# A change to a kernel

A Trainium2 kernel in Tile. Each change is traced through the code before it is run; then its result is given, and at the end why.

## The inputs

From the reference program:

~~~python
D_MODEL = 1024
BATCH = 1
SEQ = 512
DEPTH = 1
HEAD_DIM = 64
D_MIX = D_MODEL
N_HEADS_A = (D_MIX // 2) // HEAD_DIM
N_KV_A = 2
N_HEADS_B = (D_MIX // 2) // HEAD_DIM
DILATED_CONFIGS = ((128, 1), (512, 4), (2048, 16))
Q_BLOCK = 128
GRID_W = 64
ROPE_THETA = 10000.0
D_FF = 2816
EPS = 1e-6
NEG_INF = -1e30
A_Q = N_HEADS_A * HEAD_DIM
A_KV = N_KV_A * HEAD_DIM
B_QKV = N_HEADS_B * HEAD_DIM
QKV_COLS = A_Q + 2 * A_KV + 3 * B_QKV
QKV_SPLITS = (A_Q, A_Q + A_KV, A_Q + 2 * A_KV, A_Q + 2 * A_KV + B_QKV, A_Q + 2 * A_KV + 2 * B_QKV)
DEPTH_2 = 2
A_HEADS = 4
A_QK_DIM = 64
A_V_DIM = 2 * A_QK_DIM
A_QK_COLS = A_HEADS * 2 * A_QK_DIM
A_WIDTH = A_HEADS * A_V_DIM
ROPE_THETA_2 = 500000.0
ROPE_DIM = A_QK_DIM // 4
NEG_INF_2 = -1e30
C_WIDTH = 512
CONV_WIDTH = 3
R_HEADS = 4
R_QK_DIM = 64
R_V_DIM = 2 * R_QK_DIM
R_QK_COLS = R_HEADS * R_QK_DIM
R_WIDTH = R_HEADS * R_V_DIM
R_CHUNK = 128
RET_THETA = 10000.0
N_BRANCH = 3
BRANCH_WIDTH = 512
IN_COLS = sum(SPLIT_SIZES)
def setup_inputs(seed=0):
    out = dict(first_inputs(seed))
    for name, value in second_inputs(seed + 1).items():
        if name != "x":
            out[name + "_2"] = value
    return out
def setup_inputs(seed=0):
    import zlib
    import numpy as np
    out = dict(_drawn_inputs(seed))
    spreads = {}
    factors = {'ffn1_post_g': 3.504,
     'mix_post_g': 3.168,
     'q_norm_g': 6.005,
     'k_norm_g': 5.891,
     'ffn2_pre_g': 5.113,
     'ffn2_post_g': 6.965,
     'norm_g_2': 6.168,
     'attn_lambda_2': 2.84,
     'attn_subln_g_2': 200.0,
     'final_norm_g_2': 158.902}
    for name, (base, spread) in spreads.items():
        noise = np.random.default_rng([zlib.crc32(name.encode()), seed]).standard_normal(out[name].shape)
        drawn = base * np.exp(spread * noise) if base else spread * noise
        out[name] = __import__('jax').numpy.asarray(drawn.astype(out[name].dtype))
    for name, factor in factors.items():
        out[name] = (out[name] * factor).astype(out[name].dtype)
    return out
~~~

## The kernel

This version passes the check below. Parts that the changes do not touch are left out, as marked.

~~~python
import math
from collections import deque
from contextlib import ExitStack
import numpy as np
import concourse.bass as bass
import concourse.tile as tile
from concourse import mybir
from concourse.masks import make_identity
from concourse._compat import with_exitstack
F32 = mybir.dt.float32
F32R = mybir.dt.float32r
AF = mybir.ActivationFunctionType
ALU = mybir.AluOpType
AX = mybir.AxisListType
P = 128
T = 512
NT = T // P
D = 1024
KT = D // P
D_FF = 2816
FT = D_FF // P
EPS = 1e-6
LANES = {"a": 1, "r": 2}
BEHIND = {"a": 4000.0, "r": 2000.0}
SLACK = 0.0
POOL = 1
EAGER = 1000.0
STEPS = {"a": 2, "r": 3}
N_SLOTS = 71
N_PIECES = 2672
UNIT = 8
RAW_BUFS = 4
HL_BUFS = 5
FETCH_LEAD = 5
SPLIT_LEAD = 2
BIG = 1e30
VEC = {}
N_VEC = 0
# ... lines 39 to 46 left out
TABLES = ["ax_cos", "ax_sin", "rb_cos", "rb_sin", "df_cos", "df_sin", "rt_cos", "rt_sin",
          "causal", "decay0", "decay1", "decay2", "decay3"]
PERM = np.r_[0:16, 32:48, 16:32, 48:64]
class Clock:
    HOP = 110.0
    def __init__(self):
        self.t = {"pe": 0.0, "act": 0.0, "dve": 0.0, "pool": 0.0, "sp": 0.0}
        self.dma = 0.0
        self.written = {}
        self.used = {}
        self.table = None
    @staticmethod
    def span(ap):
        if ap.shape[0] == 1 or len(ap.ap) < 2:
            return 0, 1 << 30
        pitch = ap.ap[0][0]
        lo = ap.offset % pitch if pitch else 0
        return lo, lo + 1 + sum(s * (n - 1) for s, n in list(ap.ap)[1:])
    def ready(self, *aps):
        t = 0.0
        for ap in aps:
            lo, hi = self.span(ap)
            for a, b, end in self.written.get(ap.name, ()):
                if a < hi and lo < b:
                    t = max(t, end)
        return t
    def alloc(self, name, old):
        self.used[name] = self.used.get(old, 0.0)
        self.written.pop(old, None)
# ... lines 76 to 95 left out
        psum = any(str(i.space) == bass.MemoryType.PSUM for i in ins)
# ... lines 97 to 105 left out
    def note(self, eng, fn, args, kw):
# ... lines 107 to 130 left out
        end = t + self.cost(eng, fn, outs[0], ins, kw)
# ... lines 132 to 140 left out
        for o in outs:
            self.finish(o, end)
    def finish(self, out, end):
        lo, hi = self.span(out)
        w = self.written.setdefault(out.name, [])
        w[:] = [e for e in w if not (lo <= e[0] and e[1] <= hi)]
        w.append((lo, hi, end))
class Engine:
    def __init__(self, engine, name, clock):
        self._engine, self._name, self._clock = engine, name, clock
    def __getattr__(self, fn):
        f = getattr(self._engine, fn)
        if not callable(f):
            return f
        def call(*args, **kw):
            r = f(*args, **kw)
            self._clock.note(self._name, fn, args, kw)
            return r
        return call
class Engines:
    def __init__(self, nc, clock):
        self.tensor = Engine(nc.tensor, "pe", clock)
        self.vector = Engine(nc.vector, "dve", clock)
        self.scalar = Engine(nc.scalar, "act", clock)
        self.gpsimd = Engine(nc.gpsimd, "pool", clock)
        self.sync = Engine(nc.sync, "sp", clock)
class Core:
    def __init__(self, ctx, tc, wpack, xT, vecs, tables, dilated, outT):
        self.tc, self.clock = tc, Clock()
        self.nc = Engines(tc.nc, self.clock)
        self.on = {}
        self.wpack, self.xT, self.vecs_d, self.tables_d = wpack, xT, vecs, tables
        self.dilated_d, self.outT = dilated, outT
        self.wpool = ctx.enter_context(tc.tile_pool(name="weights", bufs=1))
        self.pool = ctx.enter_context(tc.tile_pool(name="slots", bufs=1))
        self.cpool = ctx.enter_context(tc.tile_pool(name="consts", bufs=1))
        self.small = ctx.enter_context(tc.tile_pool(name="small", bufs=6))
        self.psum = ctx.enter_context(tc.tile_pool(name="psum", bufs=1, space=bass.MemoryType.PSUM))
# ... lines 179 to 191 left out
        self.sb = [3, 4]
        self.si = 0
    def nm(self, s):
        self.uid += 1
        return f"{s}_{self.uid}"
    def slot(self, dtype=F32, name="s"):
        assert self.free_slots, "no slot left"
        i = self.free_slots.popleft()
        self.low = min(self.low, len(self.free_slots))
        t = self.seen(f"s{i}", self.pool.tile([P, T], dtype, tag=f"s{i}", name=self.nm(name)))
        self.slot_of[id(t)] = (i, t)
        return t
    def free(self, *ts):
        for t in ts:
            i, _ = self.slot_of.pop(id(t))
            self.free_slots.append(i)
    def cols(self, n, name="c"):
        return self.small.tile([P, n], F32, tag=f"c{n}", name=self.nm(name))
    def keep(self, n, name):
        return self.small.tile([P, n], F32, tag="keep_" + name, bufs=2, name=self.nm(name))
    def bank(self, i, name="b"):
        return self.seen(f"b{i}", self.psum.tile([P, T], F32, tag=f"b{i}", name=self.nm(name)))
    def seen(self, tag, t):
        self.clock.alloc(t.name, self.on.get(tag))
        self.on[tag] = t.name
        return t
    def gnext(self):
        self.gi += 1
        return self.gb[(self.gi - 1) % len(self.gb)]
    def gbank(self):
        return self.bank(self.gnext(), "g")
    def scores_banks(self, n):
        self.si += n
        return [self.sb[(self.si - n + i) % len(self.sb)] for i in range(n)]
    def vec(self, name, k=0, n=1):
        c = VEC[name] + k
        return self.vecs[:, c : c + n]
    def _fetch(self):
        u = self.fetched
        raw = self.seen(f"wr{u % RAW_BUFS}", self.wpool.tile([P, UNIT * P], F32, tag=f"wr{u % RAW_BUFS}", name=f"wr_{u}"))
        if u == 0:
            h = UNIT * P // 4
            for i in range(4):
                self.nc.sync.dma_start(out=raw[:, i * h : (i + 1) * h], in_=self.wpack[u][:, i * h : (i + 1) * h])
        else:
            self.nc.sync.dma_start(out=raw, in_=self.wpack[u])
        self.raw[u] = raw
        self.fetched += 1
    def split_eng(self, u):
        if u >= N_PIECES // UNIT - 3:
            return self.nc.vector
        return self.nc.gpsimd if u < self.pool_until else self.light(1200.0)
    def _split(self, eng=None):
# ... lines 245 to 247 left out
        h = self.seen(f"wh{u % HL_BUFS}", self.wpool.tile([P, UNIT * P], F32R, tag=f"wh{u % HL_BUFS}", name=f"wh_{u}"))
        l = self.seen(f"wl{u % HL_BUFS}", self.wpool.tile([P, UNIT * P], F32R, tag=f"wl{u % HL_BUFS}", name=f"wl_{u}"))
# ... lines 250 to 262 left out
        units = N_PIECES // UNIT
# ... lines 264 to 271 left out
    def add_bg(self, q, gen):
        self.queues[q].append([gen, None])
    def step(self, q, i=0):
        queue = self.queues[q]
        e = queue[i]
        try:
            e[1] = next(e[0])
        except StopIteration:
            del queue[i]
# ... lines 281 to 301 left out
    def tick(self, n=1):
        for q in ("a", "r"):
            for _ in range(n * STEPS[q]):
                i = self.can(q)
                if i is None:
                    break
                self.step(q, i)
    def drain(self, until=None):
        while (self.queues["a"] or self.queues["r"]) and not (until and until()):
# ... lines 311 to 316 left out
            if not moved:
# ... lines 318 to 321 left out
                else:
                    self.step("a")
    def mm3(self, ps, wh, wl, xh, xl, start, stop):
        mm = self.nc.tensor.matmul
        mm(ps, wh, xh, start=start, stop=False)
        mm(ps, wh, xl, start=False, stop=False)
        mm(ps, wl, xh, start=False, stop=stop)
    def gemm(self, ps, xs, descs, hooks=()):
        n = len(descs)
        for k in range(n):
            if k in hooks:
                hooks[k]()
            wh, wl = self.pieces([descs[k]])
            xh, xl = xs[k]
            self.mm3(ps, wh, wl, xh, xl, k == 0, k == n - 1)
            if k % 2 == 1:
                self.tick()
    def gemm_k_outer(self, pss, xs, desc, n, prep=None):
        for k in range(n):
            if prep is not None:
                prep(k)
            for j, ps in enumerate(pss):
                wh, wl = self.pieces([desc(j, k)])
                xh, xl = xs[k]
                self.mm3(ps, wh, wl, xh, xl, k == 0, k == n - 1)
            self.tick(2)
    def gemm_tok(self, xs, desc):
        pss = [self.gbank() for _ in range(NT)]
        n = len(xs)
        for k in range(n):
            wh, wl = self.pieces([desc(j, k) for j in range(4)])
            xh, xl = xs[k]
            for j in range(NT):
                s = slice(j * P, (j + 1) * P)
                self.mm3(pss[j], xh[:, s], xl[:, s], wh, wl, k == 0, k == n - 1)
            self.tick(2)
        return pss
    def copy(self, dst, src):
        t = self.clock.t
        if t["act"] <= t["dve"] + 120.0:
            self.nc.scalar.copy(dst, src)
        else:
            self.nc.vector.tensor_copy(dst, src)
    def scaled_col(self, ps, col, name):
        t = self.slot(F32, name)
        if self.clock.t["act"] <= self.clock.t["dve"]:
            self.nc.scalar.activation(t, ps, AF.Copy, scale=col)
        else:
            self.nc.vector.tensor_scalar(t, ps, col, None, ALU.mult)
        return t
    def light(self, extra):
        t = self.clock.t
        return self.nc.gpsimd if POOL and t["pool"] + extra < t["dve"] else self.nc.vector
    def hl(self, src, col=None, hname="h"):
        h, l = self.slot(F32R, hname), self.slot(F32R, hname + "l")
        if col is None:
            self.nc.scalar.copy(h, src)
            self.nc.vector.tensor_sub(l, src, h.bitcast(F32))
        else:
            self.nc.scalar.activation(h, src, AF.Copy, scale=col)
            self.nc.vector.scalar_tensor_tensor(l, src, col, h.bitcast(F32), ALU.mult, ALU.subtract)
        return h, l
    def scaled(self, ps, rbc, name="e"):
        t = self.slot(F32, name)
        self.nc.vector.tensor_mul(t, ps, rbc)
        return t
    def pow_cols(self, ps, n, scale):
        ms = self.cols(n, "ms")
        self.nc.vector.tensor_scalar(ms, ps, scale, EPS, ALU.mult, ALU.add)
        r = self.cols(n, "r")
        self.nc.gpsimd.tensor_tensor(r, ms, self.neghalf[:, 0:n], ALU.pow)
        return r
    def stat_cols(self, parts, bank, scale, js=range(NT)):
        ps = self.bank(bank, "stat")
        for i, j in enumerate(js):
            for n, p in enumerate(parts):
                self.nc.tensor.matmul(ps[:, i : i + 1], p[:, j * P : (j + 1) * P], self.ones,
                                      start=n == 0, stop=n == len(parts) - 1)
        return self.pow_cols(ps[:, 0 : len(js)], len(js), scale)
    def bcast(self, r, bank, js=range(NT)):
        ps = self.bank(bank, "bc")
        for i, j in enumerate(js):
            self.nc.tensor.transpose(ps[:, j * P : (j + 1) * P], r[:, i : i + 1].to_broadcast([P, P]), self.ident)
        return ps
    def widen(self, r):
        wide = self.slot(F32, "wide")
        self.nc.scalar.copy(wide.rearrange("p (j c n) -> p j c n", j=NT, c=2), r.unsqueeze(3).to_broadcast([P, NT, 2, 64]))
        return wide
    def start_norm(self):
        self.nparts = []
        self.ncount = 0
    def add_square(self, src, eng=None):
        sq = self.slot(F32, "sq")
        self.nc.scalar.activation(sq, src, AF.Square)
        self.ncount += 1
        if self.ncount == 1:
            self.nparts.append(sq)
        else:
            a = self.nparts[0]
            (eng or self.nc.vector).tensor_add(a, a, sq)
            self.free(sq)
    def end_norm(self, bank):
        r = self.stat_cols(self.nparts, bank, 1.0 / D)
        self.free(*self.nparts)
        return r
# ... lines 427 to 439 left out
        sqs = [self.slot(F32, "sq") for _ in range(split)]
# ... lines 441 to 443 left out
        def evac(i, ps, hs):
            d = KT - split + i
            nc.scalar.activation(sqs[i][:, hs], ps[:, hs], AF.Square)
            nc.scalar.activation(fs[d][:, hs], ps[:, hs], AF.Copy, scale=g(d))
            nc.vector.tensor_add(acc[:, hs], acc[:, hs], sqs[i][:, hs])
# ... lines 449 to 452 left out
        def mul(i):
            if i < len(items):
                h, k = items[i]
                nc.vector.tensor_mul(fs[k][:, halves[h]], fs[k][:, halves[h]], rps[h][:, halves[h]])
# ... lines 457 to 470 left out
        def low(i):
            h, k = items[i]
            hs = halves[h]
            xh, xl = self.xg[k]
            nc.vector.scalar_tensor_tensor(xl[:, hs], self.x[k][:, hs], self.vec(next_g, k), xh[:, hs].bitcast(F32),
                                           ALU.mult, ALU.subtract)
        done = [0]
        def item(i):
            while done[0] <= min(i, len(items) - 1):
                j = done[0]
                if j == 0:
                    mul(0)
                    add(0)
                    mul(1)
                add(j + 1)
                mul(j + 2)
                low(j)
                done[0] += 1
# ... lines 489 to 509 left out
        def stat_b():
            rps["r"] = self.stat_cols(parts, 7, 1.0 / D, (2, 3))
            self.free(*parts, *sqs)
        def bcast_b():
            rps[1] = self.bcast(rps["r"], 4, (2, 3))
# ... lines 515 to 524 left out
            def prep(k):
                self.xg.append(self.hl(self.x[k], self.vec(gname, k), "xg"))
                if k > 0:
                    self.add_square(self.x[k - 1], nc.gpsimd)
                if k % 2 == 1:
                    self.split_cap += 1
                    self._split()
# ... lines 532 to 559 left out
    def entered(self):
        r = self.end_norm(7)
        self.rcol = self.keep(NT, "rcol")
        self.nc.vector.tensor_copy(self.rcol, r)
    def entered2(self):
        ps = self.bcast(self.rcol, 6)
        self.rbc = self.slot(F32, "rbc")
        self.nc.scalar.copy(self.rbc, ps)
    def leave(self):
        for h, l in self.xg:
            self.free(h, l)
        self.xg = None
        self.free(self.rbc)
        self.rbc = None
    def ffn(self, p, next_g):
# ... lines 575 to 577 left out
        waiting = deque()
        def load(g, u):
            t = self.scaled(g, self.rbc, "t")
            nc.scalar.activation(t, t, AF.Silu)
            waiting.append((t, self.scaled(u, self.rbc, "u")))
        def act():
            if waiting:
                t, v = waiting.popleft()
                nc.vector.tensor_mul(v, v, t)
                self.free(t)
                gs.append(self.hl(v, None, "g"))
                self.free(v)
        def first():
            load(pss[0], pss[1])
            load(pss[2], pss[3])
# ... lines 593 to 622 left out
    def load_table(self, name):
        t = self.slot(F32, name)
        self.nc.sync.dma_start(out=t, in_=self.tables_d[TABLES.index(name)])
        return t
    def transposed(self, src, bank, name):
        ps = self.bank(bank, name)
        for j in range(NT):
            s = slice(j * P, (j + 1) * P)
            self.nc.tensor.transpose(ps[:, s], src[:, s], self.ident)
        return ps
    def pipeline(self, work):
        last = max(i + lag for i, (_, stages) in enumerate(work) for _, lag in stages)
        at = [[] for _ in range(last + 1)]
        for i, (u, stages) in enumerate(work):
            for n, (fn, lag) in enumerate(stages):
                at[i + lag].append((n, fn, u))
        for step in at:
            for _, fn, u in sorted(step, key=lambda e: e[0]):
                yield from fn(u)
    def attention(self, pairs, out):
        nc = self.nc
        rows = (slice(0, 64), slice(64, 128))
        units = [(p, qt) for p in range(len(pairs)) for qt in range(NT)]
        ps_of, pt_of, l_of, v_of, rl_of, o_of = {}, {}, {}, {}, {}, {}
        def scores(u):
            p, qt = u
            yield lambda: pairs[p]["ready"]()
            q, k, bias = pairs[p]["q"](), pairs[p]["k"](), pairs[p]["bias"]
            if qt == 0:
                l_of[p] = self.cols(2 * NT, "l")
            qs = slice(qt * P, (qt + 1) * P)
            sb = self.scores_banks(2)
            yield [*q, *k], sb
            ss = [self.bank(b, "sc") for b in sb]
            for i, (a, b) in enumerate(((0, 0), (0, 1), (1, 0))):
                for c in range(2):
                    nc.tensor.matmul(ss[c], q[a][rows[c], qs], k[b][rows[c], :], start=i == 0, stop=i == 2)
            for c in range(2):
                m = self.cols(1, "m")
                t = self.slot(F32, "p")
                lc = l_of[p][:, 2 * qt + c : 2 * qt + c + 1]
                if bias is None:
                    nc.vector.tensor_reduce(m, ss[c], AX.X, ALU.max, negate=True)
                    nc.scalar.activation(t, ss[c], AF.Exp, bias=m, accum_out=lc)
                else:
                    b = bias[:, (3 - qt) * P : (3 - qt) * P + T]
                    nc.vector.tensor_tensor_reduce(t, ss[c], b, 1.0, 3.0e38, ALU.add, ALU.min, m)
                    nc.scalar.activation(t, t, AF.Exp, bias=m, scale=-1.0, accum_out=lc)
                ps_of[p, qt, c] = t
            yield
        def turn(u):
            p, qt = u
            for c in range(2):
                t = ps_of.pop((p, qt, c))
                yield [t], (5 + c,)
                tp = self.transposed(t, 5 + c, "pt")
                self.free(t)
                pt = self.slot(F32, "pT")
                self.copy(pt, tp)
                pt_of[p, qt, c] = pt
            yield
        def pv(u):
            p, qt = u
            pts = [pt_of.pop((p, qt, c)) for c in range(2)]
            yield pts, (7,) if qt == 0 else ()
            if qt == 0:
                v_of[p] = self.bank(7, "pv")
            qs = slice(qt * P, (qt + 1) * P)
            for kb in range(NT):
                for c in range(2):
                    nc.tensor.matmul(v_of[p][rows[c], qs], pairs[p]["v"](kb, c), pts[c][:, kb * P : (kb + 1) * P],
                                     start=kb == 0, stop=kb == NT - 1)
            self.free(*pts)
            if qt == NT - 1:
                o = self.slot(F32, "o")
                nc.scalar.copy(o, v_of.pop(p))
                o_of[p] = o
                rl = self.cols(2 * NT, "rl")
                nc.vector.reciprocal(rl, l_of.pop(p))
                rl_of[p] = self.widen(rl.rearrange("p (j c) -> p j c", c=2))
                pairs[p]["done"]()
            yield
        def close(u):
            p, qt = u
            if qt < NT - 1:
                return
            o, rl = o_of.pop(p), rl_of.pop(p)
            yield [rl], ()
            rb = self.transposed(rl, self.gnext(), "bc2")
            self.free(rl)
            nc.vector.tensor_mul(o, o, rb)
            out.append(self.hl(o, None, "hd"))
            self.free(o)
            yield
        yield from self.pipeline([(u, ((turn, 2), (scores, 0), (pv, 3), (close, 4))) for u in units])
    def mix(self):
# ... lines 719 to 734 left out
        def rope_a():
# ... lines 736 to 744 left out
            ps = self.transposed(vaT, 6, "va")
            va.append(self.slot(F32, "va"))
            nc.scalar.copy(va[0], ps)
            self.free(vaT)
            yield
            order = (4, 0, 1, 2, 3)
            rs = []
            for i in order:
                yield [sqs[i]], (7,)
                st = self.bank(7, "qkstat")
                for j in range(NT):
                    self.nc.tensor.matmul(st[:, 2 * j : 2 * j + 2], sqs[i][:, j * P : (j + 1) * P], self.halves,
                                          start=True, stop=True)
                self.free(sqs[i])
                rs.append(self.pow_cols(st[:, 0 : 2 * NT], 2 * NT, 1.0 / 64).rearrange("p (j c) -> p j c", c=2))
            wides = []
            def widen():
                if rs:
                    yield [rs[0]], ()
                    wides.append(self.widen(rs.pop(0)))
            yield from widen()
            for i in order:
                yield from widen()
                yield [wides[0]], (6,)
                rb = self.transposed(wides[0], 6, "bc2")
                self.free(wides.pop(0))
                t = raw[i]
                nc.vector.scalar_tensor_tensor(t, t, self.kg if i == 4 else self.qg, rb, ALU.mult, ALU.mult)
# ... lines 773 to 777 left out
        vb = []
        for j, ps in enumerate(pss):
            vb.append(self.scaled_col(ps, rc[:, j : j + 1], "vb"))
        heads, ends = [], []
        kb_, qb_ = {}, {}
        def dense_done(t):
            self.free(*qk[1 + t])
            if t == 3:
                self.free(*qk[0], va[0])
        def dilated_done(p):
            self.free(*qb_[p])
            self.free(*kb_[p])
            if p == 3:
                ends.append(p)
        pairs = [dict(q=lambda t=t: qk[1 + t], k=lambda: qk[0], bias=None, ready=lambda t=t: 0 in qk and t + 1 in qk, done=lambda t=t: dense_done(t),
                      v=lambda kb, c: va[0][:, kb * P + c * 64 : kb * P + c * 64 + 64]) for t in range(4)]
        pairs += [dict(q=lambda p=p: qb_[p], k=lambda p=p: kb_[p], bias=self.dilated, ready=lambda p=p: p in qb_ and p in kb_, done=lambda p=p: dilated_done(p),
                       v=lambda kb, c, p=p: vb[kb][:, (2 * p + c) * 64 : (2 * p + c + 1) * 64]) for p in range(4)]
        for p in range(4):
            for base, scale, dest in ((10, 1.0, kb_), (6, -0.125, qb_)):
# ... lines 798 to 800 left out
                self.gemm(ps, self.xg, [("w_qkv", 0, k, sel) for k in range(KT)])
                if p == 0 and dest is kb_:
                    self.gb, self.sb = [0, 1, 2], [3, 4]
                    self.add_bg("a", self.attention(pairs, heads))
                t = self.slot(F32, "qkb")
                nc.vector.scalar_tensor_tensor(t, ps, scale, self.rbc, ALU.mult, ALU.mult)
                self.add_bg("r", self.rope(t, rb_cos, rb_sin, self.mask16, dest, p))
        self.leave()
        self.gb, self.sb = [0], [1, 2, 3, 4]
        self.drain(lambda: ends)
        self.free(rb_cos, rb_sin, *vb)
        def desc(k, d):
            if k < 4:
                return ("w_out", 0, np.r_[k * 64 : k * 64 + 64, (k + 4) * 64 : (k + 5) * 64], d)
            return W("w_out", 0, k, d)
# ... lines 816 to 818 left out
    def layer(self, li, entered):
# ... lines 820 to 823 left out
            self.gb = [0, 1, 2, 3, 5, 4]
            self.gi = 0
            pss = [self.gbank() for _ in range(4)]
            self.gemm_k_outer(pss, self.xg, desc, KT)
        else:
            pss = self.begin_group(f"norm_g{li}", desc)
        df_cos, df_sin = self.load_table("df_cos"), self.load_table("df_sin")
        rt_cos, rt_sin = self.load_table("rt_cos"), self.load_table("rt_sin")
        causal = self.load_table("causal")
        aq, ak = {}, {}
        for n in range(4):
            ps = self.gbank()
            hooks = {0: {5: self.entered}, 1: {4: self.entered2}}.get(n, ())
            self.gemm(ps, self.xg, [W(w, li, k, 4 + n) for k in range(KT)], hooks)
            if n == 0:
                held = ps
                continue
            if n == 1:
                for i, p in enumerate(pss):
                    t = self.slot(F32, "aq")
                    nc.vector.scalar_tensor_tensor(t, p, -0.125, self.rbc, ALU.mult, ALU.mult)
                    self.add_bg("r", self.rope(t, df_cos, df_sin, self.mask8, aq, i))
                self.add_bg("r", self.rope(self.scaled(held, self.rbc, "ak"), df_cos, df_sin, self.mask8, ak, 0))
            self.add_bg("r", self.rope(self.scaled(ps, self.rbc, "ak"), df_cos, df_sin, self.mask8, ak, n))
        rc = self.rcol
        def tokens(base, name):
            pss = self.gemm_tok(self.xg, lambda j, k: W(w, li, k, base + j))
            return [self.scaled_col(ps, rc[:, j : j + 1], name) for j, ps in enumerate(pss)]
        avs = tokens(8, "av")
        raw_a, raw_r, a_out, r_out, c_out = [], [], [], [], []
        rvs = tokens(36, "rv")
        self.gb, self.sb = [0, 1, 2], [3, 4]
        rqk = [{}, {}]
        def heads():
            def between():
                self.free(df_cos, df_sin, causal, *avs)
            def ready():
                self.free(rt_cos, rt_sin)
                return [self.load_table(f"decay{h}") for h in range(4)]
            def end(decay):
                self.free(*decay, *rvs, *(t for i in range(2) for hl in rqk[i].values() for t in hl))
            yield from self.pipeline(self.diff_attention(li, aq, ak, avs, causal, raw_a, between)
                                     + self.retention(rqk[0], rqk[1], rvs, ready, raw_r, end))
        self.add_bg("a", heads())
        for n in range(2):
            for i, base in enumerate((32, 34)):
                off = (base + n) * P
                sel = np.r_[off + PERM, off + 64 + PERM]
                ps = self.gbank()
                self.gemm(ps, self.xg, [(w, li, k, sel) for k in range(KT)])
                self.add_bg("r", self.rope(self.scaled(ps, self.rbc, "rqk"), rt_cos, rt_sin, self.mask16, rqk[i], n))
        convs = {}
        def conv(c, u, t, b):
            y = t
            nc.vector.tensor_mul(u, u, t)
            yield
            wc = [self.vec(f"conv{li}", 4 * i + c) for i in range(3)]
            nc.vector.tensor_scalar(y, u, wc[2], None, ALU.mult)
            nc.vector.scalar_tensor_tensor(y[:, 1:T], u[:, 0 : T - 1], wc[1], y[:, 1:T], ALU.mult, ALU.add)
            yield
            nc.vector.scalar_tensor_tensor(y[:, 2:T], u[:, 0 : T - 2], wc[0], y[:, 2:T], ALU.mult, ALU.add)
            self.free(u)
            yield
            nc.vector.tensor_mul(y, y, b)
            self.free(b)
            convs[c] = y
            yield
        for c in range(4):
            got = []
            for base in (16, 24, 20):
                ps = self.gbank()
                self.gemm(ps, self.xg, [W(w, li, k, base + c) for k in range(KT)])
                got.append(self.scaled(ps, self.rbc, "cv"))
            self.add_bg("r", conv(c, *got))
        zs = {}
        for name, base in (("c", 28), ("a", 12), ("r", 40)):
            for n in range(4):
                ps = self.gbank()
                self.gemm(ps, self.xg, [W(w, li, k, base + n) for k in range(KT)])
                zs[name, n] = self.scaled(ps, self.rbc, "z" + name)
        def finish():
            for name, src, out in (("c", convs, c_out), ("a", raw_a, a_out), ("r", raw_r, r_out)):
                for n in range(4):
                    yield lambda: n in src if src is convs else len(src) > n
                    z = zs.pop((name, n))
                    nc.scalar.activation(z, z, AF.Silu)
                    nc.vector.tensor_mul(z, z, src[n])
                    self.free(src[n])
                    yield
                    out.append(self.hl(z, None, name))
                    self.free(z)
                    yield
# ... lines 916 to 918 left out
        def gate(i, d):
            ps = self.gbank()
            self.gemm(ps, self.xg, [W(w, li, k, 44 + 8 * i + d) for k in range(KT)])
            return self.scaled(ps, self.rbc, "gate")
# ... lines 923 to 925 left out
        for d in range(KT):
            gs = ahead.pop(d, None) or [gate(i, d) for i in range(3)]
            m = None
            for g in gs:
                nc.scalar.activation(g, g, AF.Sigmoid)
            for i in (1, 0, 2):
# ... lines 932 to 937 left out
                else:
                    nc.vector.tensor_add(m, m, g)
                    self.free(g)
            merged.append(self.hl(m, None, "mg"))
            self.free(m)
        for br in brs:
# ... lines 944 to 947 left out
        if li == 0:
            self.xg = []
            self.start_norm()
            for d in range(KT):
                ps = self.gbank()
                self.gemm(ps, merged, [desc(k, d) for k in range(KT)])
                nc.vector.tensor_add(self.x[d], self.x[d], ps)
                self.xg.append(self.hl(self.x[d], self.vec("norm_g1", d), "xg"))
                self.add_square(self.x[d], nc.gpsimd)
        else:
# ... lines 958 to 960 left out
    def final(self, xs, desc):
# ... lines 962 to 970 left out
        acc = self.nparts[0]
        sqs = [self.slot(F32, "sq") for _ in range(split)]
        kept = {}
        def evac(i, ps, hs):
            d = KT - split + i
            x = self.x[d][:, hs]
            nc.vector.tensor_add(x, x, ps[:, hs])
            nc.scalar.activation(sqs[i][:, hs], x, AF.Square)
            nc.scalar.activation(x, x, AF.Copy, scale=self.vec("final_g", d))
            if i < split - 1:
                nc.vector.tensor_add(acc[:, hs], acc[:, hs], sqs[i][:, hs])
        half = T // 2
        outs = {}
        def store(h, d, r, eng=nc.vector):
            hs = slice(h * half, (h + 1) * half)
            if d % 4 == 0:
                outs[h, d // 4] = self.wpool.tile([P, 4 * half], F32, tag=f"wr{2 * h + d // 4}", name=f"out_{h}_{d}")
            o = outs[h, d // 4]
            eng.tensor_mul(o[:, d % 4 * half : (d % 4 + 1) * half], self.x[d][:, hs], r[:, hs])
            n = 2 if h == 1 else 4
            if d % n == n - 1:
                nc.sync.dma_start(out=self.outT[d - n + 1 : d + 1, :, hs].rearrange("k p t -> p k t"),
                                  in_=o[:, (d % 4 - n + 1) * half : (d % 4 + 1) * half].rearrange("p (k t) -> p k t", k=n))
        parts = [acc, sqs[-1]]
        step = 0
        for h in range(2):
            hs = slice(h * half, (h + 1) * half)
            for i in range(split):
                ps = self.bank(3 * h + i, "pf")
                for k in range(KT):
                    if h == 0:
                        kept[i, k] = self.pieces([desc(k, KT - split + i)])
                    self.mm3(ps[:, hs], *kept[i, k], xs[k][0][:, hs], xs[k][1][:, hs], k == 0, k == KT - 1)
                    step += h
                    if step == 4:
                        r = self.stat_cols(parts, 7, 1.0 / D, (0, 1))
                    elif step == 10:
                        rps = self.bcast(r, 6, (0, 1))
                    elif 10 < step <= 10 + KT:
                        store(0, step - 11, rps)
                evac(i, ps, hs)
        r = self.stat_cols(parts, 7, 1.0 / D, (2, 3))
        rps = self.bcast(r, 4, (2, 3))
        rb = self.slot(F32, "rb")
        nc.scalar.copy(rb[:, half:T], rps[:, half:T])
        for d in range(KT):
            pool = d in (3, 5)
            store(1, d, rb if pool else rps, nc.gpsimd if pool else nc.vector)
    def lambdas(self, li):
        nc = self.nc
        lam_init = 0.8 - 0.6 * math.exp(-0.3 * li)
        lam = self.cpool.tile([P, 1], F32, name=f"lam{li}")
        gsub = self.cpool.tile([P, 1], F32, name=f"gsub{li}")
# ... lines 1024 to 1038 left out
    def diff_attention(self, li, q, k, vs, causal, out, done):
        nc = self.nc
        rows = (slice(0, 64), slice(64, 128))
        lam, gsub = self.lam[li]
        w_of, t_of, v_of, n_of = {}, {}, {}, {}
        def scores(u):
            h, qt = u
            yield lambda: h in q and h in k
            n = (qt + 1) * P
            qs = slice(qt * P, (qt + 1) * P)
            l_cols = self.cols(2, "dl")
            pp = []
            sb = self.scores_banks(2)
            yield [*q[h], *k[h]], sb
            ss = [self.bank(b, "dsc") for b in sb]
            for i, (a, b) in enumerate(((0, 0), (0, 1), (1, 0))):
                for c in range(2):
                    nc.tensor.matmul(ss[c][:, 0:n], q[h][a][rows[c], qs], k[h][b][rows[c], 0:n], start=i == 0, stop=i == 2)
            for c in range(2):
                p = self.slot(F32, "dp")
                m = self.cols(1, "dm")
                nc.vector.tensor_tensor_reduce(p[:, 0:n], ss[c][:, 0:n], causal[:, (3 - qt) * P : T], 1.0, 3.0e38,
                                               ALU.add, ALU.min, m)
                nc.scalar.activation(p[:, 0:n], p[:, 0:n], AF.Exp, bias=m, scale=-1.0, accum_out=l_cols[:, c : c + 1])
                pp.append(p)
            yield
            r = self.cols(2, "dr")
            nc.vector.reciprocal(r, l_cols)
            nc.vector.tensor_mul(r[:, 1:2], r[:, 1:2], lam)
            nc.vector.tensor_scalar(pp[1][:, 0:n], pp[1][:, 0:n], r[:, 1:2], None, ALU.mult)
            nc.vector.scalar_tensor_tensor(pp[0][:, 0:n], pp[0][:, 0:n], r[:, 0:1], pp[1][:, 0:n], ALU.mult, ALU.subtract)
            self.free(pp[1])
            w_of[u] = pp[0]
            if qt == NT - 1:
                self.free(*q[h])
                self.free(*k[h])
            yield
        def turn(u):
            h, qt = u
            n = (qt + 1) * P
            p = w_of.pop(u)
            yield [p], (5,)
            tp = self.bank(5, "dpt")
            for j in range(qt + 1):
                s = slice(j * P, (j + 1) * P)
                nc.tensor.transpose(tp[:, s], p[:, s], self.ident)
            self.free(p)
            pt = self.slot(F32, "dpT")
            self.copy(pt[:, 0:n], tp[:, 0:n])
            t_of[u] = pt
            yield
        def pv(u):
            h, qt = u
            pt = t_of.pop(u)
            yield [pt], (7,) if qt == 0 else ()
            if qt == 0:
                v_of[h] = self.bank(7, "dv")
            for kb in range(qt + 1):
                nc.tensor.matmul(v_of[h][:, qt * P : (qt + 1) * P], pt[:, kb * P : (kb + 1) * P],
                                 vs[kb][:, h * P : (h + 1) * P], start=kb == 0, stop=kb == qt)
            self.free(pt)
            if qt == NT - 1:
                o, sq = self.head_norm1(v_of.pop(h))
                ss = self.cols(NT, "ss")
                nc.vector.tensor_reduce(ss, by_token(sq), AX.X, ALU.add)
                self.free(sq)
                n_of[h] = o, self.pow_cols(ss, NT, 1.0 / P)
                if h == 3:
                    done()
            yield
        def by_token(t):
            return t.rearrange("p (j n) -> p j n", j=NT)
        def norm2(u):
            h, qt = u
            if qt == NT - 1:
                yield [n_of[h][1]], ()
                o, r = n_of[h]
                nc.vector.tensor_mul(by_token(o), by_token(o), r.unsqueeze(2).to_broadcast([P, NT, P]))
                yield
        def norm3(u):
            h, qt = u
            if qt == NT - 1:
                o, _ = n_of.pop(h)
                yield [o], (6,)
                tp = self.transposed(o, 6, "dnT")
                self.free(o)
                t = self.slot(F32, "dn")
                nc.scalar.activation(t, tp, AF.Copy, scale=gsub)
                out.append(t)
                yield
        units = [(h, qt) for h in range(4) for qt in range(NT)]
        return [(u, ((turn, 2), (scores, 0), (pv, 3), (norm2, 4), (norm3, 6))) for u in units]
    def head_norm1(self, ps):
        sq = self.slot(F32, "hsq")
        self.nc.scalar.activation(sq, ps, AF.Square)
        o = self.slot(F32, "ho")
        self.nc.scalar.copy(o, ps)
        return [o, sq]
    def head_norm2(self, st):
        st.append(self.stat_cols([st[1]], self.gnext(), 1.0 / P))
        self.free(st[1])
    def head_norm3(self, st):
        o, _, r = st
        self.nc.vector.tensor_mul(o, o, self.bcast(r, 6))
        return o
    def retention(self, q, k, vs, ready, out, done):
        nc = self.nc
        s_of, v_of, n_of, decay = {}, {}, {}, []
        def scores(u):
            h, kb = u
            if h == 0 and kb == 0:
                yield lambda: len(q) == 2 and len(k) == 2
                decay.extend(ready())
            r = slice((h % 2) * 64, (h % 2) * 64 + 64)
            n = T - kb * P
            kh, kl = k[h // 2]
            qh, ql = q[h // 2]
            sb = self.scores_banks(1)
            yield [kh, kl, qh, ql], sb
            s = self.bank(sb[0], "rsc")
            self.mm3(s[:, 0:n], kh[r, kb * P : (kb + 1) * P], kl[r, kb * P : (kb + 1) * P],
                     qh[r, kb * P : T], ql[r, kb * P : T], True, True)
            t = self.slot(F32, "rs")
            nc.vector.tensor_mul(t[:, 0:n], s[:, 0:n], decay[h][:, 0:n])
            s_of[u] = t
            yield
        def pv(u):
            h, kb = u
            t = s_of.pop(u)
            yield [t], (7,) if kb == 0 else ()
            if kb == 0:
                v_of[h] = self.bank(7, "rv")
            nc.tensor.matmul(v_of[h][:, kb * P : T], vs[kb][:, h * P : (h + 1) * P], t[:, 0 : T - kb * P],
                             start=kb == 0, stop=kb == NT - 1)
            self.free(t)
            if kb == NT - 1:
                n_of[h] = self.head_norm1(v_of.pop(h))
                if h == 3:
                    done(decay)
            yield
        def norm2(u):
            h, kb = u
            if kb == NT - 1:
                yield [n_of[h][1]], ()
                self.head_norm2(n_of[h])
                yield
        def norm3(u):
            h, kb = u
            if kb == NT - 1:
                yield [n_of[h][2]], (6,)
                out.append(self.head_norm3(n_of.pop(h)))
                yield
        units = [(h, kb) for h in range(4) for kb in range(NT)]
        return [(u, ((scores, 0), (pv, 3), (norm2, 5), (norm3, 7))) for u in units]
    def begin(self):
        nc = self.nc
        self.vecs = self.cpool.tile([P, N_VEC], F32, name="vecs")
        n = VEC["lam0"]
        nc.scalar.dma_start(out=self.vecs[:, 0:n], in_=self.vecs_d[:, 0:n])
        self.x = [self.slot(F32, "x") for _ in range(KT)]
        for k in range(KT):
            nc.sync.dma_start(out=self.x[k], in_=self.xT[k])
            if k in (0, 2, 4, 6):
                self._fetch()
        warm = self.cpool.tile([P, 1], F32, name="warm")
        nc.vector.memset(warm, 0.0)
        nc.scalar.activation(warm, warm, AF.Copy, scale=1.0)
        self.ident = self.cpool.tile([P, P], F32, name="ident")
        make_identity(self.tc.nc, self.ident)
        self.ones = self.cpool.tile([P, 1], F32, name="ones")
        nc.vector.memset(self.ones, 1.0)
        self.neghalf = self.cpool.tile([P, 40], F32, name="neghalf")
        nc.gpsimd.memset(self.neghalf, -0.5)
        self.dilated = self.cpool.tile([P, 896], F32, name="dilated")
        self.halves = self.vec("halves", 0, 2)
        self.half_g = {}
        for p in ("ffn1", "ffn2"):
            self.half_g[p] = self.cpool.tile([P, KT], F32, name=p + "_half_g")
            nc.gpsimd.tensor_scalar(self.half_g[p], self.vec(p + "_post_g", 0, KT), 0.5, None, ALU.mult)
        self.qg = self.cpool.tile([P, 1], F32, name="qg")
        nc.gpsimd.tensor_scalar(self.qg, self.vec("q_norm_g"), 0.125, None, ALU.mult)
        self.kg = self.vec("k_norm_g")
        self.mask16 = [i ^ 16 for i in range(32)]
        self.mask8 = [i ^ 8 if i < 16 else i for i in range(32)]
        self.pending = None
        self.lam = {}
    def run(self):
        self.begin()
        self.ffn("ffn1", "mix_pre_g")
        self.mix()
        for li in range(2):
            self.add_bg("r", self.lambdas(li))
        self.ffn("ffn2", "norm_g0")
        self.layer(0, False)
        self.layer(1, True)
        assert len(self.order) == N_PIECES
def W(name, i, k, n):
    return (name, i, k, n)
def block(inputs, desc):
    name, i, k, n = desc
    w = inputs[name][i]
    rows = slice(k * P, (k + 1) * P) if isinstance(k, int) else k
    w = w[rows]
    return w[:, n * P : (n + 1) * P] if isinstance(n, int) else w[:, n]
@with_exitstack
def kernel_body(ctx: ExitStack, tc: tile.TileContext, order, *aps):
    with tc.manual_schedule():
        core = Core(ctx, tc, *aps)
        core.run()
    order.extend(core.order)
def rope_tables():
    f = np.float32
    pos = np.arange(T)
    def angles(p, freqs):
        return p.astype(f)[:, None] * freqs.astype(f)[None, :]
    def both(cos, sin):
        return [np.tile(cos, (2, 1)).astype(f), np.tile(sin, (2, 1)).astype(f)]
# ... lines 1256 to 1264 left out
    def paired(fr, order, half, dims):
        a = angles(pos, fr).astype(np.float64)
        cos, sin = np.ones((64, T)), np.zeros((64, T))
        for r, d in enumerate(order):
            if d < dims:
                cos[r] = np.cos(a[:, d % half])
                sin[r] = np.sin(a[:, d % half]) * (-1 if d < half else 1)
        return both(cos, sin)
# ... lines 1273 to 1278 left out
    p, j = np.arange(P)[:, None], np.arange(T)[None, :]
    out.append(np.where(j <= 384 + p, 0.0, BIG))
    for h in range(4):
        lg = math.log(1.0 - 2.0 ** (-5.0 - h))
        d = j - p
        out.append(np.where(d >= 0, np.exp(np.maximum(d, 0) * lg) * 0.125, 0.0))
    return np.ascontiguousarray(np.stack(out).astype(f))
def dilated_table():
    diff = np.arange(896)[None, :] - 384 - np.arange(P)[:, None]
    count = ((np.abs(diff) <= 64).astype(int) + ((np.abs(diff) <= 256) & (diff % 4 == 0)) + (diff % 16 == 0))
    return np.where(count > 0, -np.log(np.maximum(count, 1)), BIG).astype(np.float32)
def pack_vectors(inp):
    f = np.float32
    v = np.zeros((P, N_VEC), f)
    def put(name, a):
        v[:, VEC[name] : VEC[name] + a.shape[1]] = a
# ... lines 1295 to 1297 left out
    put("q_norm_g", np.tile(inp["q_norm_g"][0], 2)[:, None])
    put("k_norm_g", np.tile(inp["k_norm_g"][0], 2)[:, None])
# ... lines 1300 to 1306 left out
def kernel(**inputs):
# ... lines 1308 to 1311 left out
    units = N_PIECES // UNIT
# ... lines 1313 to 1319 left out
    aps = [nc.dram_tensor("wpack", (units, P, UNIT * P), dt, kind="ExternalInput").ap()]
    for n in ("xT", "vecs", "tables", "dilated"):
        aps.append(nc.dram_tensor(n, arrays[n].shape, dt, kind="ExternalInput").ap())
    aps.append(nc.dram_tensor("out_0_dram", (KT, P, T), dt, kind="ExternalOutput").ap())
# ... lines 1324 to 1334 left out
~~~

## The check

Each version is built for the chip and then run in the instruction-level simulator with its race detector on. The run must end, and the outputs must be finite and agree with the reference within bounds. A version can fail by a data race, a semaphore race, a deadlock, NaN or inf, wrong values, a read of memory that it has not written, or a refusal by the build. The simulator fills memory that was never written with NaN and refuses most reads of bytes that still belong to an earlier tile. Tile gives a tile its slot at its first write; tiles of one tag take their slots in the order in which the code first writes them, while other ready work may be reordered; a deadlock over slots is found when the kernel is built. The race detector takes semaphore waits and drains, with what follows from them, as order. Queue order serves between TensorE's matmuls and transposes, except in the row-tile case below; on another engine it does not order a compute instruction's write after an earlier compute instruction's read, whatever the distance. It also counts as data races, when nothing orders them, two engines on one PSUM bank and 32-partition quadrant, reads included; two matmuls from different row tiles of one tiling mode into one bank and quadrant; and two Pool instructions in which different Q7 cores both read or both write the same 16 partitions, the cores being counted from each operand's start partition. A wait on an engine's compute instruction covers its earlier compute instructions. Most reads of SBUF or PSUM bytes last written under another tensor's name are refused, padding included.

## Change 1, to the kernel above

~~~diff
--- before.py
+++ after.py
@@ -860,8 +860,8 @@
             def ready():
                 self.free(rt_cos, rt_sin)
                 return [self.load_table(f"decay{h}") for h in range(4)]
-            def end(decay):
-                self.free(*decay, *rvs, *(t for i in range(2) for hl in rqk[i].values() for t in hl))
+            def end(p):
+                self.free(*rqk[0][p], *rqk[1][p])
             yield from self.pipeline(self.diff_attention(li, aq, ak, avs, causal, raw_a, between)
                                      + self.retention(rqk[0], rqk[1], rvs, ready, raw_r, end))
         self.add_bg("a", heads())
@@ -1119,8 +1119,8 @@
             h, qt = u
             if qt == NT - 1:
                 o, _ = n_of.pop(h)
-                yield [o], (6,)
-                tp = self.transposed(o, 6, "dnT")
+                yield [o], (5,)
+                tp = self.transposed(o, 5, "dnT")
                 self.free(o)
                 t = self.slot(F32, "dn")
                 nc.scalar.activation(t, tp, AF.Copy, scale=gsub)
@@ -1134,62 +1134,87 @@
         o = self.slot(F32, "ho")
         self.nc.scalar.copy(o, ps)
         return [o, sq]
-    def head_norm2(self, st):
-        st.append(self.stat_cols([st[1]], self.gnext(), 1.0 / P))
-        self.free(st[1])
-    def head_norm3(self, st):
-        o, _, r = st
-        self.nc.vector.tensor_mul(o, o, self.bcast(r, 6))
-        return o
     def retention(self, q, k, vs, ready, out, done):
         nc = self.nc
-        s_of, v_of, n_of, decay = {}, {}, {}, []
+        rows = (slice(0, 64), slice(64, 128))
+        s_of, v_of, o_of, r_of, decay, vhl = {}, {}, {}, {}, [], []
         def scores(u):
-            h, kb = u
-            if h == 0 and kb == 0:
+            p, kb = u
+            if u == (0, 0):
                 yield lambda: len(q) == 2 and len(k) == 2
                 decay.extend(ready())
-            r = slice((h % 2) * 64, (h % 2) * 64 + 64)
+                for v in vs[:-1]:
+                    vhl.append(self.hl(v, None, "rvh"))
+                    self.free(v)
+                    yield
             n = T - kb * P
-            kh, kl = k[h // 2]
-            qh, ql = q[h // 2]
-            sb = self.scores_banks(1)
-            yield [kh, kl, qh, ql], sb
-            s = self.bank(sb[0], "rsc")
-            self.mm3(s[:, 0:n], kh[r, kb * P : (kb + 1) * P], kl[r, kb * P : (kb + 1) * P],
-                     qh[r, kb * P : T], ql[r, kb * P : T], True, True)
-            t = self.slot(F32, "rs")
-            nc.vector.tensor_mul(t[:, 0:n], s[:, 0:n], decay[h][:, 0:n])
-            s_of[u] = t
+            sb = self.scores_banks(2)
+            yield [*k[p], *q[p]], sb
+            ss = [self.bank(b, "rsc") for b in sb]
+            for i, (a, b) in enumerate(((0, 0), (0, 1), (1, 0))):
+                for c in range(2):
+                    nc.tensor.matmul(ss[c][:, 0:n], k[p][a][rows[c], kb * P : (kb + 1) * P], q[p][b][rows[c], kb * P : T],
+                                     start=i == 0, stop=i == 2)
+            got = []
+            for c in range(2):
+                t = self.slot(F32, "rs")
+                nc.vector.tensor_mul(t[:, 0:n], ss[c][:, 0:n], decay[2 * p + c][:, 0:n])
+                if kb == NT - 1:
+                    got.append((t,))
+                    continue
+                h, l = self.slot(F32R, "rsh"), self.slot(F32R, "rsl")
+                nc.scalar.copy(h[:, 0:n], t[:, 0:n])
+                self.light(600.0).tensor_sub(l[:, 0:n], t[:, 0:n], h.bitcast(F32)[:, 0:n])
+                self.free(t)
+                got.append((h, l))
+            s_of[u] = got
             yield
         def pv(u):
-            h, kb = u
-            t = s_of.pop(u)
-            yield [t], (7,) if kb == 0 else ()
-            if kb == 0:
-                v_of[h] = self.bank(7, "rv")
-            nc.tensor.matmul(v_of[h][:, kb * P : T], vs[kb][:, h * P : (h + 1) * P], t[:, 0 : T - kb * P],
-                             start=kb == 0, stop=kb == NT - 1)
-            self.free(t)
+            p, kb = u
+            n = T - kb * P
+            for c, t in enumerate(s_of.pop(u)):
+                h = slice((2 * p + c) * P, (2 * p + c + 1) * P)
+                yield t, (6 + c,) if kb == 0 else ()
+                if kb == 0:
+                    v_of[c] = self.bank(6 + c, "rv")
+                ps = v_of[c][:, kb * P : T]
+                if kb < NT - 1:
+                    vh, vl = vhl[kb]
+                    self.mm3(ps, vh[:, h], vl[:, h], t[0][:, 0:n], t[1][:, 0:n], kb == 0, False)
+                else:
+                    nc.tensor.matmul(ps, vs[kb][:, h], t[0][:, 0:n], start=False, stop=True)
+                self.free(*t)
             if kb == NT - 1:
-                n_of[h] = self.head_norm1(v_of.pop(h))
-                if h == 3:
-                    done(decay)
+                o_of[p] = [self.head_norm1(v_of.pop(c)) for c in range(2)]
+                self.free(*decay[2 * p : 2 * p + 2])
+                done(p)
+                if p == 1:
+                    self.free(vs[-1], *(t for hl in vhl for t in hl))
             yield
         def norm2(u):
-            h, kb = u
+            p, kb = u
             if kb == NT - 1:
-                yield [n_of[h][1]], ()
-                self.head_norm2(n_of[h])
+                sqs = [sq for _, sq in o_of[p]]
+                yield sqs, (5,)
+                ps = self.bank(5, "stat")
+                for c, sq in enumerate(sqs):
+                    for j in range(NT):
+                        nc.tensor.matmul(ps[:, NT * c + j : NT * c + j + 1], sq[:, j * P : (j + 1) * P], self.ones,
+                                         start=True, stop=True)
+                self.free(*sqs)
+                r_of[p] = self.pow_cols(ps[:, 0 : 2 * NT], 2 * NT, 1.0 / P)
                 yield
         def norm3(u):
-            h, kb = u
+            p, kb = u
             if kb == NT - 1:
-                yield [n_of[h][2]], (6,)
-                out.append(self.head_norm3(n_of.pop(h)))
+                r = r_of.pop(p)
+                for c, (o, _) in enumerate(o_of.pop(p)):
+                    yield [r], (5,)
+                    nc.vector.tensor_mul(o, o, self.bcast(r[:, c * NT : (c + 1) * NT], 5))
+                    out.append(o)
                 yield
-        units = [(h, kb) for h in range(4) for kb in range(NT)]
-        return [(u, ((scores, 0), (pv, 3), (norm2, 5), (norm3, 7))) for u in units]
+        units = [(p, kb) for p in range(2) for kb in range(NT)]
+        return [(None, ())] * 2 + [(u, ((pv, 1), (scores, 0), (norm2, 2), (norm3, 3))) for u in units]
     def begin(self):
         nc = self.nc
         self.vecs = self.cpool.tile([P, N_VEC], F32, name="vecs")
~~~

### Trace

1. The diff, in its order.
 - `end(decay)` becomes `end(p)`: it frees `rqk[0][p]` and `rqk[1][p]` only.
 - Diff attention's `norm3` moves its transposes from bank 6 to bank 5.
 - `head_norm2` and `head_norm3` are removed.
 - Retention `scores`: two heads per unit, three `rvs` split into `vhl`, two score banks, score tiles split into F32R `rsh`/`rsl`.
 - Retention `pv`: banks 6 and 7, `mm3` for kb 0 to 2, F32 for kb 3; it frees decays, `vs[-1]` and `vhl`.
 - Retention `norm2`/`norm3`: bank 5, one 8-column statistic, tag `c8`.
 - The unit list becomes 8 units behind two empty ones, with new lags and stage order.

2. Pipeline schedule. Diff units have i=0..15, the empty entries 16 and 17, retention units 18..25. An entry `(None, ())` adds nothing to `last` or `at`. Diff `pv(3,3)` falls at step 18, `norm2` at 19, `norm3` at 21. Retention `scores(0,0)` falls at 18, `pv(0,0)` at 19, `scores(0,3)` at 21, `pv(0,3)` at 22, `norm2` at 23, `norm3` at 24; pair 1 has `scores(1,0)` at 22, `pv(1,0)` at 23, `pv(1,3)` at 26, `norm2` at 27, `norm3` at 28. `last` is 28, so every index of `at` exists.

3. Does `pv` consume a unit before its scores exist? `pv` is stage 0 with lag 1, so `pv(0,0)` at step 19 runs before `scores(0,1)`, and `s_of[(0,0)]` was set at step 18. One unit is outstanding at a time. This closes at once.

4. Banks 6 and 7 are held open by `v_of[c]` from kb 0 to kb 3. Could another tile of tag b6 or b7 be written in between and strand the old one? Diff's last bank-7 tile is read by `head_norm1` at step 18, before `pv(0,0)` at 19. Diff's bank-6 user has moved to 5. Pair 1 opens at step 23 after pair 0's `head_norm1` at 22. `entered` (bank 7) and `entered2` (bank 6) are hooks that run before `add_bg("a", heads())`. GEMMs use `gb` [0, 1, 2] there. `rope` and the tail of `layer` around 916 are left out, so no conflict can be read from them. The printed lines show no overlap.

5. Bank 5 users: diff `turn` (last at step 17), diff `norm3` (17 and 21), retention `norm2` (23, 27) and `norm3` (24, 28). Each generator allocates, writes, and emits its reader before its next yield, so no bank-5 tile spans another. Tile holds the next first write until the old tile's accessors finish; PE, ACT and DVE therefore do not meet in that bank.

6. Row tiles. `k[p][a][rows[c], ...]` starts at partition 0 or 64, so c=0 and c=1 are different row tiles. Do they meet in one bank and quadrant? `scores_banks(2)` with `sb` [3, 4] returns two distinct banks, one for each c. When a bank is reused, the DVE multiply that read the old tile and its release stand between the matmuls. PV matmuls use all 128 rows, also in banks of their own. Closed.

7. Score accumulation: products (k-high,q-high), (k-high,q-low), (k-low,q-high), start at i=0, stop at i=2, over columns 0:n with n = 512, 384, 256, 128. This matches the old `mm3`. `decay[2 * p + c]` gives heads 0..3, each starting at its diagonal block as before.

8. PV accumulation. kb=0: `mm3` starts on columns 0:512 of the bank, which clears and sets all bits. kb=1 uses 128:512 and kb=2 uses 256:512, both `start=False`. kb=3 adds an F32 product on 384:512 with `stop=True`. By the Trainium skill's PSUM page, a matmul without `first_mm` accumulates where the bit is set. Each c has its own bank, so neither start clears the other's bits. Mixed F32R and F32 is across separate instructions, each with both operands of one dtype: `vh`/`vl` with `rsh`/`rsl`, and `vs[3]` with `t`.

9. Operands of the split. `nc.scalar.copy(h[:, 0:n], t[:, 0:n])` writes F32R; `tensor_sub` writes `l` F32R from `t` and `h.bitcast(F32)[:, 0:n]`. All are SBUF slots starting at partition 0, so GPSIMD is legal when `light(600.0)` picks it, and its cores own the same partitions throughout. `pv` reads exactly 0:n, so unwritten columns are never read. For kb=3 the F32 tile is kept as a one-tuple and `t[0]` reads its 128 written columns.

10. Is `vhl` complete before use? `scores(0,0)` builds three pairs before its score matmuls, and all of it is emitted at step 18; `vhl[0]` is first read at 19. `rvs` were emitted by `tokens(36, "rv")` before the queue entry. The originals 0..2 are freed after their split; `vs[-1]` lives until `p == 1` at kb=3. No later line in `layer` reads `rvs`.

11. Freeing. `decay[0:2]` are freed at step 22, after `scores(0,3)` at 21; `decay[2:4]` at 26. `rqk[..][0]` goes with them, and pair 1 reads index 1. Each `s_of` tile is freed once. `sqs` are freed in `norm2`, while `norm3` takes only `o`. No tile is freed twice, and none is used after its free.

12. Statistics. `v_of` is [channels, tokens], so `sq[:, j*P:(j+1)*P]` against `ones` gives a token's sum over 128 channels, at column 4c+j. Each is a single start/stop matmul; a later start clears bits, not data, so earlier columns survive. `pow_cols` covers 8 columns, inside `neghalf`'s 40. Tag `c8` has 6 buffers; two are used per pair, and `r` is read one step later. Printed other `c8` users belong to `mix`, which has drained.

13. Output scale. `bcast(r[:, c*4:(c+1)*4], 5)` transposes columns 0..3 of the slice into 128-column blocks, giving r by token on every partition. `tensor_mul(o, o, ps)` has one PSUM input. `out` receives heads 0, 1, 2, 3, the order that `finish` indexes.

14. Could the 71 slots run out and trip `assert self.free_slots`? Added: net 3 for `vhl`, and four rather than several single score tiles, with a brief fifth. Offsetting this, retention starts two steps later, when diff's pipeline has emptied, and `between` returns 7 slots at step 18; pair 0's decays and q/k return 6 at step 22. `z` and conv occupancy depends on `can` and `cost`, left out, so the total cannot be formed.

15. The yield formats: `yield t, (6 + c,)` passes a tuple of tiles, where older lines pass lists; `ready(*aps)` takes either. `can` is left out, so its unpacking is not visible. The removed norm helpers have no remaining printed caller.

16. Weighing: no printed step fails. The riskiest new access is the open accumulation in banks 6 and 7, closed by diff's `norm3` moving to `self.transposed(o, 5, "dnT")` and by `norm2`/`norm3` of retention using bank 5. The residual risk is the slot assertion or an unseen bank user. The forecast is a pass.

Verdict before the run: it passes the check (chance of passing: 77 in 100).

### Result

The version passed the check.

## Why change 1 passed

A near version deadlocked:

~~~text
DeadlockException: Deadlock detected!
Tile rv_1303_10048 (needed by I-10049, InstMatmult from kernel.py::156) is waiting for a slot of tag 'b7' of pool 'psum' (bufs=1); all of that tag's slots are held by dv_1275_9909.
Tile wr_199_10197 (needed by I-10198, InstDMACopy from kernel.py::156) is waiting for a slot of tag 'wr3' of pool 'weights' (bufs=1); all of that tag's slots are held by wr_195_9921.
If the tiles on a line above must be live at the same time, raise bufs= for their tag or give some of them another tag.
  line 1350, in kernel: with tile.TileContext(nc) as tc:
~~~

From that version to this one:

~~~diff
--- before.py
+++ after.py
@@ -1215,5 +1215,5 @@
                 yield
         units = [(p, kb) for p in range(2) for kb in range(NT)]
-        return [(u, ((pv, 1), (scores, 0), (norm2, 2), (norm3, 3))) for u in units]
+        return [(None, ())] * 2 + [(u, ((pv, 1), (scores, 0), (norm2, 2), (norm3, 3))) for u in units]
     def begin(self):
         nc = self.nc
~~~

The easiest break is bank 7, held open across steps by one accumulation after another. Diff attention's `v_of[h] = self.bank(7, "dv")` for head 3 is first written at step 15 (unit 12, lag 3). Its last matmul and the reads in `head_norm1` come at step 18 (unit 15, lag 3).

Without the padding, retention units start at index 16. Then `(pv, 1)` puts `pv(0,0)` at step 17, and its c=1 write to `self.bank(6 + c, "rv")` needs b7 while dv still has matmuls to come at steps 17 and 18. `pv` is stage 0, so it even precedes diff's `pv` in step 17. The message says this: `rv_1303_10048` waits for `b7`, held by `dv_1275_9909`. The PSUM tags have one buffer, so the release needs instructions that are issued behind the waiting matmul. The `wr_199` line is likely the weight stream stalled behind it; the message does not prove that.

With `[(None, ())] * 2`, the units start at 18 and `pv(0,0)` at 19, after dv is read out. Bank 6 relies on diff's last `norm3`, at step 21, using bank 5, because retention holds bank 6 from step 19 to step 22. The rule comes from the code's order and the message.

On a chip. No chip run of this version is shown, and a pass in the simulator leaves that open.

The trace in hindsight. Steps 2 and 4 decided it: dv is read at step 18 and `pv(0,0)` comes at 19.

Step 14 is false in "when diff's pipeline has emptied": at step 18 diff's `pv(3,3)` is still to be emitted, then `norm2` at 19 and `norm3` at 21. Its 7 slots come back only after `scores(0,0)`, since `scores` is stage 1 and diff's `pv` stage 2.

Step 5 lists "diff `norm3` (17 and 21)"; the full list is 9, 13, 17 and 21, without effect.

Step 16 credits bank 5 for both banks; that closes bank 6, while the two empty entries close bank 7.

Steps 4, 14 and 15 left doubts over unprinted lines; the pass settles the slot assertion, bank users and yield format for this build.

To carry over. When a change shortens a stage's lag or reuses a one-buffer PSUM tag in a step-scheduled pipeline, compute the step of the old tile's last read and of the new tile's first write, including stage order within a step.
